# A change to a kernel

A Trainium2 kernel in Tile. Each change is traced through the code before it is run; then its result is given, and at the end why.

## The inputs

From the reference program:

~~~python
D_MODEL = 1024
BATCH = 1
SEQ = 512
DEPTH = 1
MIX_WIDTH = D_MODEL
GMLP_WIDTH = MIX_WIDTH // 2
RWKV_WIDTH = MIX_WIDTH - GMLP_WIDTH
HEAD_DIM = 64
GMLP_HEADS = GMLP_WIDTH // HEAD_DIM
RWKV_HEADS = RWKV_WIDTH // HEAD_DIM
CHUNK = 128
DECAY_LORA = 32
ICLR_LORA = 32
GATE_LORA = 96
RWKV_PROJ = 3 * RWKV_WIDTH + DECAY_LORA + ICLR_LORA + GATE_LORA
IN_WIDTH = 2 * GMLP_WIDTH + RWKV_PROJ
N_GROUPS = 4
EXPERTS_PER_GROUP = 8
N_EXPERTS = N_GROUPS * EXPERTS_PER_GROUP
TOP_K = 2
EXPERT_HIDDEN = 512
MOE_BLOCK = 128
RMS_EPS = 1e-6
LN_EPS = 1e-5
GN_EPS = 64e-5
DEPTH_2 = 2
PLE_DIM = 256
N_EVEN = (DEPTH_2 + 1) // 2
N_ODD = DEPTH_2 // 2
SSD_HEADS = 16
SSD_HEAD_DIM = 64
SSD_INNER = SSD_HEADS * SSD_HEAD_DIM
SSD_GROUPS = 2
SSD_HPG = SSD_HEADS // SSD_GROUPS
SSD_STATE = 128
SSD_CONV = 4
SSD_CHUNK = 128
SSD_XBC = SSD_INNER + 2 * SSD_GROUPS * SSD_STATE
SC_DIM = 1024
SC_CONV = 3
MIX_IN = SSD_INNER + SSD_XBC + SSD_HEADS + 3 * SC_DIM
MIX_OUT = SSD_INNER + SC_DIM
def setup_inputs(seed=0):
    out = dict(first_inputs(seed))
    for name, value in second_inputs(seed + 1).items():
        if name != "x":
            out[name + "_2"] = value
    return out
def setup_inputs(seed=0):
    import zlib
    import numpy as np
    out = dict(_drawn_inputs(seed))
    spreads = {}
    factors = {'ada_b': 4.974,
     'norm1_g': 3.462,
     'gmlp_ln_w': 7.621,
     'gmlp_ln_b': 29.05,
     'gmlp_bs': 3.46,
     'rwkv_w2': 6.962,
     'rwkv_a0': 2.727,
     'rwkv_k_k': 26.138,
     'rwkv_k_a': 5.449,
     'rwkv_gn_w': 27.071,
     'rwkv_gn_b': 46.335,
     'norm2_g': 3.524,
     'router_group_b': 8.0,
     'router_expert_b': 22.628,
     'ssd_conv_b_2': 8.0,
     'ssd_d_2': 4.399,
     'ssd_norm_w_2': 29.595,
     'b_qkv_2': 8.0,
     'attn_sinks_2': 8.0,
     'b_o_2': 5.052,
     'b_ple_gate_2': 8.0}
    for name, (base, spread) in spreads.items():
        noise = np.random.default_rng([zlib.crc32(name.encode()), seed]).standard_normal(out[name].shape)
        drawn = base * np.exp(spread * noise) if base else spread * noise
        out[name] = jnp.asarray(drawn.astype(out[name].dtype))
    for name, factor in factors.items():
        out[name] = (out[name] * factor).astype(out[name].dtype)
    return out
~~~

## The kernel

This version passes the check below. Parts that the changes do not touch are left out, as marked.

~~~python
import math
from contextlib import ExitStack
from itertools import zip_longest
import numpy as np
import concourse.bass as bass
import concourse.tile as tile
from concourse import mybir
F32 = mybir.dt.float32
F32R = mybir.dt.float32r
BF16 = mybir.dt.bfloat16
I32 = mybir.dt.int32
U32 = mybir.dt.uint32
AF = mybir.ActivationFunctionType
OP = mybir.AluOpType
AX = mybir.AxisListType
PSUM = bass.MemoryType.PSUM
T = 512
WT = 1024
D = 1024
DC = D // 128
E05 = math.exp(-0.5)
ALPHA = 4.0 ** 0.25
PV = {}
_pv_n = 0
def _pv(name, cols):
    global _pv_n
    PV[name] = (_pv_n, cols)
    _pv_n += cols
# ... lines 29 to 36 left out
NPV = _pv_n
_zr = 1024
WIN_GROUPS = [np.arange(_zr + 1536, _zr + 1664), np.arange(_zr + 1568, _zr + 1696)]
# ... lines 40 to 43 left out
WOUT_A = 6
def k_split(n, kk=8):
    return [min(WT // n, kk - k) for k in range(0, kk, WT // n)]
def pack_cols(w, groups):
    out = []
    for g in groups:
        k = 0
        for kt in k_split(len(g), w.shape[0] // 128):
            out.append(w[k * 128:(k + kt) * 128][:, g].reshape(kt, 128, len(g)).transpose(1, 0, 2).reshape(128, -1))
            k += kt
    return np.concatenate(out, axis=1)
CONST = {}
def _const_array(which):
# ... lines 57 to 59 left out
    row = lambda v: np.broadcast_to(np.asarray(v, np.float32)[None, :], (128, len(v)))
    if which == "c0":
        parts = [("ident", (p == q)), ("ones", np.ones((128, 128))), ("su", (p <= q))]
    elif which == "c1":
        parts = [
            ("bd", (p // 64 == q // 64)),
            ("i64", (ph == q64)),
            ("mu64", (ph < q64)),
            ("mui64", (ph <= q64)),
        ]
        for s in (2, 4, 8, 16, 32):
            parts.append((f"lv{s}", (ph // (2 * s) == q64 // (2 * s)) & (ph % (2 * s) >= s) & (q64 % (2 * s) < s)))
        parts.append(("lv1", ph // 2 == q64 // 2))
        parts.append(("cstart", np.broadcast_to(np.arange(T)[None, :] % 64 != 0, (128, T))))
# ... lines 74 to 87 left out
    for name, a in parts:
        CONST[name] = (which, n, a.shape[1])
        n += a.shape[1]
    return np.concatenate([np.asarray(a, np.float32) for _, a in parts], axis=1)
CONSTS = {n: _const_array(n) for n in ("c0", "c1", "c2", "c3")}
QPERM = np.concatenate([np.arange(64 * h, 64 * h + 64) for c_ in range(2) for i_ in range(4)
# ... lines 94 to 97 left out
    def pv(v):
        return np.asarray(v).reshape(-1, 128).T
# ... lines 100 to 145 left out
class Core:
    def __init__(self, tc, ctx, A):
        self.tc, self.nc, self.A, self.ctx = tc, tc.nc, A, ctx
        nc = self.nc
        pool = lambda **k: ctx.enter_context(tc.tile_pool(**k))
        self.cp = pool(name="cp", bufs=1)
        self.psx = None
        self.pvt = self.cp.tile([128, NPV], F32, name="pvt")
        nc.sync.dma_start(self.pvt, A["pv"])
        self.cst = {}
        self.const("c0", self.cp)
    def const(self, n, pool):
        self.cst[n] = pool.tile([128, CONSTS[n].shape[1]], F32, name="cst_" + n)
        self.nc.sync.dma_start(self.cst[n], self.A[n])
    def c(self, n):
        w, o, m = CONST[n]
        return self.cst[w][:, o:o + m]
    def pv(self, n, i=None):
        o, m = PV[n]
        return self.pvt[:, o:o + m] if i is None else self.pvt[:, o + i:o + i + 1]
    def open_x(self):
        self.xs = ExitStack()
        self.xp = self.xs.enter_context(self.tc.tile_pool(name="xp", bufs=1, side="right", reuse_waits="tile"))
        self.x = self.xp.tile([128, DC, T], F32, name="x")
    def close_x(self):
        self.xs.close()
    def banks(self, **n):
        if self.psx:
            self.psx.close()
        self.psx = ExitStack()
        self.ctx.push(self.psx)
        self.psp = {k: self.psx.enter_context(self.tc.tile_pool(name="ps_" + k, bufs=v, space=PSUM))
                    for k, v in n.items()}
    def weights(self, es, raw, hi, lo):
        self.raw, self.hip, self.lop = ([es.enter_context(self.tc.tile_pool(name=n, bufs=b, reuse_waits="tile"))]
                                        for n, b in (("raw", raw), ("hip", hi), ("lop", lo)))
    def mm(self):
        return self.psp["mm"].tile([128, T], F32, name="mm")
    def aux(self, tag="aux"):
        return self.psp[tag].tile([128, T], F32, name=tag)
    def wtile(self, pools, dt, name):
        return pools[0].tile([128, WT], dt, name=name)
    def load(self, src, kt, n):
        r = self.wtile(self.raw, F32, "raw")
        self.nc.sync.dma_start(r[:, :kt * n].rearrange("p (k n) -> p k n", k=kt), src)
        return r, kt, n
    def conv(self, r, kt, n):
        nc = self.nc
        m = kt * n
        hi, lo = self.wtile(self.hip, F32R, "whi"), self.wtile(self.lop, F32R, "wlo")
        nc.scalar.activation(hi[:, :m], r[:, :m], AF.Copy)
        nc.vector.tensor_tensor(lo[:, :m], r[:, :m], hi[:, :m], op=OP.subtract)
        return [(hi[:, i * n:(i + 1) * n], lo[:, i * n:(i + 1) * n]) for i in range(kt)]
    def prep(self, src, kt, n):
        return self.conv(*self.load(src, kt, n))
    def prep_cols(self, w, c0, n, k0=0, kn=None):
        kn = kn or w.shape[0] // 128
        per = WT // n
        out = []
        k = k0
        while k < k0 + kn:
            kt = min(per, k0 + kn - k)
            out += self.prep(w[k * 128:(k + kt) * 128, c0:c0 + n].rearrange("(k p) n -> p k n", p=128), kt, n)
            k += kt
        return out
    def mm3(self, ps, w, xh, xl, start, stop):
        nc = self.nc
        h, l = w
        nc.tensor.matmul(ps, h, xh, start=start, stop=False)
        nc.tensor.matmul(ps, h, xl, start=False, stop=False)
        nc.tensor.matmul(ps, l, xh, start=False, stop=stop)
    def split(self, src, xh, xl):
        self.nc.scalar.activation(xh, src, AF.Copy)
        self.nc.vector.tensor_tensor(xl, src, xh, op=OP.subtract)
    def linear(self, ws, x, evac, k_outer=False):
        n = ws[0][0].shape[1]
        nm = n // 128
        K = len(ws)
# ... lines 224 to 237 left out
    def rsqrt(self, v, r0, tmp=None):
        nc = self.nc
        nc.scalar.activation(r0, v, AF.Abs_reciprocal_sqrt)
        if tmp is None:
            nc.vector.tensor_tensor(v, v, r0, op=OP.mult)
            nc.vector.scalar_tensor_tensor(v, v, -0.5, r0, op0=OP.mult, op1=OP.mult)
        else:
            nc.scalar.activation(tmp, r0, AF.Square)
            nc.vector.scalar_tensor_tensor(v, v, -0.5, tmp, op0=OP.mult, op1=OP.mult)
        nc.vector.scalar_tensor_tensor(r0, v, 1.5, r0, op0=OP.add, op1=OP.mult)
        return r0
class Weave:
    HOP = 0.15
    def __init__(self):
        self.now, self.done, self.tasks, self.beats, self.free = 0.0, set(), [], [], dict(v=0.0, a=0.0)
    def add(self, name, gen, after=(), pace=None, lead=0.0):
        self.tasks.append(dict(name=name, gen=gen, after=set(after), ready=None, pace=pace, lead=lead))
    def beat(self, gen, start, period):
        self.beats.append([start, period, gen])
    def then(self, ops):
        at = self.now
        for op in ops.split():
            at = max(at + self.HOP, self.free[op[0]]) + float(op[1:])
            self.free[op[0]] = at
        return at + self.HOP if ops else at
    def run(self, until=None):
        while any(t["name"] == until for t in self.tasks) if until else self.tasks:
# ... lines 265 to 272 left out
            for t in can:
                if t["ready"] is None:
                    t["ready"] = self.now
            t = min(can, key=lambda t: t["ready"] - (t["lead"] if t["ready"] <= self.now else 0.0))
            self.now = max(self.now, t["ready"])
            r = next(t["gen"], None)
            if r is None:
                self.tasks.remove(t)
                self.done.add(t["name"])
# ... lines 282 to 288 left out
    def end(self):
        for b in self.beats:
            for _ in b[2] or ():
                pass
def rms(K, t, xs, out):
    nc, c = K.nc, K.c
    ss = K.aux()
    for k in range(DC):
        sq = t(k % 2)
        nc.scalar.activation(sq, xs[k], AF.Square)
        nc.tensor.matmul(ss, c("ones"), sq, start=(k == 0), stop=(k == DC - 1))
    v = t(2)
    nc.vector.tensor_scalar(v, ss, 1.0 / D, 1e-6, op0=OP.mult, op1=OP.add)
    r = K.rsqrt(v, t(3), t(0))
    for k in range(DC):
        nc.vector.tensor_tensor(out(k), xs[k], r, op=OP.mult)
def modulate(K, xs, gname, mod, sh, sc, out):
    nc = K.nc
    G = K.cp.tile([128, DC], F32, name="nG")
    nc.vector.scalar_tensor_tensor(G, mod[:, sc * 8:sc * 8 + 8], 1.0, K.pv(gname), op0=OP.add, op1=OP.mult)
    for k in range(DC):
        xn = out(k)
        sk = mod[:, sh * 8 + k:sh * 8 + k + 1]
        if k % 2:
            nc.scalar.activation(xn, xs[k], AF.Identity, scale=G[:, k:k + 1], bias=sk)
        else:
            nc.vector.tensor_scalar(xn, xs[k], G[:, k:k + 1], sk, op0=OP.mult, op1=OP.add)
        yield xn
def first(K, dbg):
    tc, nc, A = K.tc, K.nc, K.A
    K.banks(mm=2, aux=2, inv=1, ix=1, it=1, seq=1)
    es = ExitStack()
    K.weights(es, 3, 3, 3)
    pool = lambda **k: es.enter_context(tc.tile_pool(**k))
    act = pool(name="act", bufs=8)
    er = ExitStack()
    rw = er.enter_context(tc.tile_pool(name="rw", bufs=1))
    rw2 = er.enter_context(tc.tile_pool(name="rw2", bufs=3))
    rt_ = ExitStack()
    rt = rt_.enter_context(tc.tile_pool(name="rt", bufs=2))
    t = lambda n: rt.tile([128, T], F32, name="s_" + n, bufs=2)
# ... lines 330 to 333 left out
    for h in range(2):
        for i in range(4):
            k = 4 * h + i
            xt = act.tile([128, T], F32, name="xl")
            nc.sync.dma_start(xt, A["xT"][128 * k:128 * k + 128, :])
            xin.append(xt)
    mod = K.cp.tile([128, 48], F32, name="mod")
    def ada_rows(c0):
        ps = [K.mm(), K.mm()]
# ... lines 343 to 348 left out
        row = K.wtile(K.lop, F32, "wlo")
        for i in range(2):
            nc.scalar.activation(row[:1, i * 512:(i + 1) * 512], ps[i][:1], AF.Copy)
        pt = K.aux()
        for i in range(8):
            nc.tensor.matmul(pt[:, i:i + 1], row[:1, i * 128:(i + 1) * 128], c("ones")[:1, :1], start=True, stop=True)
        o = c0 // 128
        nc.vector.tensor_tensor(mod[:, o:o + 8], pt[:, :8], pv("ada_b")[:, o:o + 8], op=OP.add)
    def ada_steps(c0, n=WT):
        acc = K.wtile(K.lop, F32, "wlo") if n == WT else rw.tile([128, n], F32, name="acc")
# ... lines 359 to 365 left out
        ps = K.aux()
# ... lines 367 to 376 left out
    for xn in modulate(K, xin, "norm1_g", mod, 0, 1, lambda k: nt_(k % 2)):
        xh = act.tile([128, T], F32R, name="xh")
        xl = act.tile([128, T], F32R, name="xl")
# ... lines 380 to 384 left out
    def win(g):
        n = len(WIN_GROUPS[g])
        ws, o = [], off[g]
        for kt in k_split(n):
            ws += K.prep(A["w_in"][:, o:o + kt * n].rearrange("p (k n) -> p k n", k=kt), kt, n)
            o += kt * n
        return ws
    def wout(m):
        if m < 8:
            o = m * WOUT_A * 128
            return K.prep(A["w_out_a"][:, o:o + WOUT_A * 128].rearrange("p (k n) -> p k n", k=WOUT_A), WOUT_A, 128)
        m -= 8
        return K.prep(A["w_out_b"][m * 128:(m + 1) * 128, None, :], 1, 1024)
# ... lines 398 to 400 left out
    AHEAD = 2
    def take():
        while todo and len(made) < AHEAD + 1:
            made.append(todo.pop(0)())
        return made.pop(0)
    omm = rw.tile([128, 14], F32, name="omm")
    o = PV["mu_l0"][0]
    nc.vector.tensor_scalar(omm, pvt[:, o:o + 14], -1.0, 1.0, op0=OP.mult, op1=OP.add)
    oka = rw.tile([128, 4], F32, name="oka")
    nc.vector.tensor_scalar(oka, pv("k_a"), -1.0, 1.0, op0=OP.mult, op1=OP.add)
    def shift(ps, out, name, i):
        col = PV[name][0] + i
        nc.scalar.activation(out, ps, AF.Copy, scale=omm[:, col - o:col - o + 1])
        nc.vector.scalar_tensor_tensor(out[:, 1:], ps[:, :T - 1], pvt[:, col:col + 1], out[:, 1:],
                                       op0=OP.mult, op1=OP.add)
    wa2 = rw.tile([64, 512], F32, name="wa2")
    nc.gpsimd.dma_start(wa2, A["wa2"])
    g2 = rw.tile([128, 512], F32, name="g2")
    nc.gpsimd.memset(g2[:32], 0.0)
    nc.gpsimd.dma_start(g2[32:], A["g2"])
    lx = rw.tile([128, T], F32, name="lx")
    lg = rw.tile([128, T], F32, name="lg")
    ps = [K.mm(), K.mm()]
# ... lines 424 to 431 left out
    Z = {}
    yT = {}
    keep = lambda n: rw2.tile([128, T], F32, name="q_" + n)
    def lin_pair(j):
        for m in range(3):
            ws = take()
            ps = K.mm()
            for k in range(8):
                K.mm3(ps, ws[k], *h[k], start=(k == 0), stop=(k == 7))
                if k < 7:
                    yield (0.64, "", "a0.95 v1.13") if k == 0 else (0.64, "")
            o = rt.tile([128, T], F32, name="z_" + "rkv"[m])
            shift(ps, o, ("mu_r", "mu_k", "mu_v")[m], j)
            Z[j, m] = o
            yield (0.64, "", "a0.57 v0.66") if m < 2 else (0.64, "a0.57 v0.66")
    c8 = lambda t: t.rearrange("p (c t) -> p c t", t=64)
    HS = (slice(0, 64), slice(64, 128))
    CC = [slice(i * 64, (i + 1) * 64) for i in range(8)]
    mb = lambda n, w=8: c(n)[:, None, :].to_broadcast([128, w, 64])
    ST = {}
    def prod(l, r, same=False, bank="aux"):
        ps = K.aux(bank)
        for cc in CC:
            for s in HS:
                nc.tensor.matmul(ps[s, cc], l[s, cc], r[s] if same else r[s, cc], start=True, stop=True)
        return ps
    def tok(src, o):
        ps = K.aux()
        for cc in CC:
            for s in HS:
                nc.tensor.matmul(ps[s, cc], src[s, cc], c("i64")[s], start=True, stop=True)
        nc.scalar.activation(o, ps, AF.Copy)
        return o
    def rwkv_a(j):
        r, k, v = Z[j, 0], Z[j, 1], Z[j, 2]
        js = slice(j * 128, (j + 1) * 128)
        ps = K.aux()
        nc.tensor.matmul(ps, wa2[:32, js], lx[:32], start=True, stop=True)
        sg = t("sg")
        nc.scalar.activation(sg, ps, AF.Sigmoid, bias=pv("w0", j))
        yield 0.43, "", "a1.85"
        ps = K.aux()
        nc.tensor.matmul(ps, wa2[32:64, js], lx[32:64], start=True, stop=True)
        a = t("a")
        nc.scalar.activation(a, ps, AF.Sigmoid, bias=pv("a0", j))
        kk = t("kk")
        nc.vector.tensor_scalar(kk, k, pv("k_k", j), None, op0=OP.mult)
        sq = t("kt")
        nc.scalar.activation(sq, kk, AF.Square)
        yield 0.43, "a0.57 v0.4 a0.52"
        cs = t("cs")
        nc.vector.tensor_tensor_scan(cs, c("cstart"), sg, 0.0, op0=OP.mult, op1=OP.add)
        dm = t("dm")
        nc.vector.tensor_tensor(c8(dm), c8(cs), c8(cs)[:, :, 31:32].to_broadcast([128, 8, 64]), op=OP.subtract)
        fc = rw2.tile([128, 8], F32, name="q_fc")
        nc.vector.tensor_tensor(fc[:, :7, None], c8(dm)[:, :7, 63:64], c8(cs)[:, 1:, 31:32], op=OP.add)
        nc.vector.tensor_tensor(sg, dm, sg, op=OP.subtract)
        ps = K.aux()
# ... lines 490 to 500 left out
        art = rw2.tile([128, 8, 2, 64], F32, name="q_art")
        nc.vector.tensor_tensor(kk, kk, ri, op=OP.mult)
        nc.vector.tensor_tensor(bt, kk, a, op=OP.mult)
        nc.vector.tensor_tensor(art[:, :, 1, :], c8(r), c8(e1), op=OP.mult)
        nc.vector.tensor_tensor(bt, bt, e1i, op=OP.mult)
        nc.vector.scalar_tensor_tensor(art[:, :, 0, :], c8(kk), -1.0, c8(ep), op0=OP.mult, op1=OP.mult)
        yield 0, "a1.8 a0.52 v0.66 v0.66 v0.6 v0.6 v0.6 v0.66 v0.66", "a1.8 a0.52 a0.52 a0.1"
        btt = tok(bt, keep("btt"))
        yield 1.28, "", "a0.5"
        nt = rw.tile([128, T], F32, name="s_nt", bufs=2)
        arb = keep("arb")
        def within(src, oa, orr):
            for hf in range(2):
                ps = K.aux()
                pq = ps.rearrange("p (c u t) -> p c u t", c=4, u=2)
                for ci in range(4):
                    ch = hf * 4 + ci
                    for s in HS:
                        nc.tensor.matmul(ps[s, ci * 128:(ci + 1) * 128], src[s, CC[ch]],
                                         art[s, ch].rearrange("p u t -> p (u t)"), start=True, stop=True)
                fs = slice(hf * 4, hf * 4 + 4)
                nc.vector.tensor_tensor(c8(oa)[:, fs, :], pq[:, :, 0, :], mb("mu64", 4), op=OP.mult)
                nc.vector.tensor_tensor(c8(orr)[:, fs, :], pq[:, :, 1, :], mb("mui64", 4), op=OP.mult)
                yield 1.1, "", "v0.34 v0.34"
        yield from within(bt, nt, arb)
        ST[j] = dict(nt=nt)
        nc.scalar.activation(a, a, AF.Identity, scale=pv("k_a", j), bias=oka[:, j:j + 1])
        k2 = a
# ... lines 529 to 533 left out
        nc.vector.scalar_tensor_tensor(k2, r, pv("r_k", j), k2, op0=OP.mult, op1=OP.mult)
        vt = tok(v, t("sg"))
        yield 1.28, "a0.7 v0.6 v0.6", "v0.66 a0.5"
        ktt = tok(kt, t("dm"))
        yield 1.28, "", "a0.5"
        aak, ark = t("cs"), t("e1")
        yield from within(kt, aak, ark)
        ps = K.aux()
        nc.tensor.matmul(ps, c("bd"), k2, start=True, stop=True)
        bon = keep("bon")
        nc.vector.tensor_tensor(bon, ps, v, op=OP.mult)
        yield 0.85, "", "v0.6"
        S = keep("S")
        nc.scalar.activation(S, prod(ktt, vt), AF.Copy)
        yield 1.28, "", "a0.5"
        U, y1 = keep("U"), rw2.tile([128, T], F32, name="q_y1", bufs=4)
        nc.scalar.activation(U, prod(aak, vt), AF.Copy)
        yield 1.28, "", "a0.5"
        nc.scalar.activation(y1, prod(vt, ark), AF.Copy)
        yield 1.28, "", "a0.5"
        ST[j].update(art=art, bon=bon, btt=btt, S=S, arb=arb, U=U, y1=y1, fc=fc)
    def rwkv_inv(j):
        nt = ST[j]["nt"]
        X, XT = rw.tile([128, T], F32, name="s_X"), keep("XT")
        nc.vector.tensor_tensor(c8(XT), c8(nt), mb("lv1"), op=OP.mult)
        nc.vector.tensor_tensor(c8(XT), c8(XT), mb("i64"), op=OP.add)
        ps = prod(nt, c("i64"), same=True, bank="inv")
        nc.vector.tensor_tensor(c8(X), c8(ps), mb("lv1"), op=OP.mult)
        nc.vector.tensor_tensor(c8(X), c8(X), mb("i64"), op=OP.add)
        yield 1.28, "v0.6 v0.6"
        px, pt = K.aux("ix"), K.aux("it")
        for o, i in ((px, X), (pt, XT)):
            for s in HS:
                nc.tensor.matmul(o[s], c("i64")[s], i[s], start=True, stop=False, skip_group_check=True)
        def grow(o, l, r, last):
            for cc in CC:
                for s in HS:
                    nc.tensor.matmul(o[s, cc], l[s, cc], r[s, cc], start=False, stop=last, skip_group_check=True)
        for sz in (2, 4, 8, 16, 32):
            ps = prod(nt, X, bank="inv")
            P = rw.tile([128, T], F32, name="s_P")
            nc.vector.tensor_tensor(c8(P), c8(ps), mb(f"lv{sz}"), op=OP.mult)
            yield 1.28, "v0.6"
            if sz < 32:
                grow(px, XT, P, sz == 16)
                nc.scalar.activation(X, px, AF.Copy)
                yield 1.28, "", "a0.48"
            grow(pt, P, XT, sz == 32)
            nc.scalar.activation(XT, pt, AF.Copy)
            yield 1.28, "a0.48"
        ST[j]["XT"] = XT
    def rwkv_seq(j):
        q = ST[j]
        art, btt, S, U, XT, fc = q["art"], q["btt"], q["S"], q["U"], q["XT"], q["fc"]
        for ch in range(8):
            cc = CC[ch]
            if ch:
                pc = CC[ch - 1]
                ps = K.aux("seq")
                for s in HS:
                    nc.tensor.matmul(ps[s, :64], art[s, ch, 0, :], S[s, pc], start=True, stop=True)
                nc.vector.tensor_tensor(U[:, cc], ps[:, :64], U[:, cc], op=OP.add)
                yield 0.15, "v0.2"
            ps = K.aux("seq")
            for s in HS:
                nc.tensor.matmul(ps[s, :64], XT[s, cc], U[s, cc], start=True, stop=True)
            nc.scalar.activation(U[:, cc], ps[:, :64], AF.Copy)
            yield 0.15, "a0.3"
            if ch < 7:
                ps = K.aux("seq")
                for s in HS:
                    nc.tensor.matmul(ps[s, :64], btt[s, cc], U[s, cc], start=True, stop=True)
                if ch:
                    nc.vector.tensor_tensor(S[:, cc], S[:, cc], S[:, pc], op=OP.add)
                nc.vector.tensor_scalar(S[:, cc], S[:, cc], fc[:, ch:ch + 1], None, op0=OP.mult)
                nc.vector.scalar_tensor_tensor(S[:, cc], ps[:, :64], fc[:, ch:ch + 1], S[:, cc],
                                               op0=OP.mult, op1=OP.add)
                yield 0.15, "v0.2", "v0.3"
    def rwkv_out(j):
# ... lines 613 to 615 left out
        py = K.aux()
        for ch in range(8):
            cc = CC[ch]
            for s in HS:
                if ch:
                    nc.tensor.matmul(py[s, cc], S[s, CC[ch - 1]], art[s, ch, 1, :], start=True, stop=False)
                nc.tensor.matmul(py[s, cc], U[s, cc], arb[s, cc], start=(ch == 0), stop=True)
            if ch % 2:
                yield 0.64, ""
        y = q["y1"]
        nc.vector.tensor_tensor(y, py, y, op=OP.add)
        ps = K.aux()
# ... lines 628 to 630 left out
        sq = rw.tile([128, T], F32, name="o_sq")
        nc.scalar.activation(sq, y, AF.Square)
        ps = K.aux()
        nc.tensor.matmul(ps, c("bd"), sq, start=True, stop=True)
        nc.vector.tensor_scalar(sq, ps, 1.0 / 64, 64e-5, op0=OP.mult, op1=OP.add)
        ri = K.rsqrt(sq, rw.tile([128, T], F32, name="o_ri"))
# ... lines 637 to 640 left out
        ps = K.aux()
        nc.tensor.matmul(ps, g2[:, js], lg, start=True, stop=True)
        nc.vector.tensor_tensor(y, y, ps, op=OP.mult)
    vn = []
    def gmlp_v(q):
        wv = take()
        for b in range(4):
            ps = K.mm()
            bs = slice(b * 128, (b + 1) * 128)
            for k in range(8):
                xh, xl = h[k]
                wh, wl = wv[k]
                nc.tensor.matmul(ps[:, :256], xh[:, bs], wh, start=(k == 0), stop=False)
                nc.tensor.matmul(ps[:, :256], xl[:, bs], wh, start=False, stop=False)
                nc.tensor.matmul(ps[:, :256], xh[:, bs], wl, start=False, stop=(k == 7))
                if k % 2:
                    yield 0.64, ""
            if q == 0:
                vn.append(rw.tile([128, 512], F32, name="vn", bufs=4))
# ... lines 660 to 663 left out
            st = rw2.tile([128, 6], F32, name="gst")
            nc.vector.bn_stats(st, v)
            ag = rw2.tile([128, 2], F32, name="gag")
            nc.vector.bn_aggr(ag, st)
            sd = rw2.tile([128, 1], F32, name="gsd")
            nc.vector.tensor_scalar(sd, ag[:, 1:2], 1e-5, None, op0=OP.add)
            rs = K.rsqrt(sd, rw2.tile([128, 1], F32, name="grs"))
            nc.vector.tensor_scalar(v, v, ag[:, 0:1], rs, op0=OP.subtract, op1=OP.mult)
    gm = []
    def gmlp_u():
# ... lines 674 to 681 left out
        for i in range(2):
            w3 = wsT[i].rearrange("p (h t) -> p h t", t=128)
            nc.gpsimd.dma_start(w3, A["gmlp_wsT"][:, 4 * i:4 * i + 4, :])
            nc.vector.tensor_tensor(w3, w3, c("su")[:, None, :].to_broadcast([128, 4, 128]), op=OP.mult)
        bst = t("kt")
        bs_ = A["gmlp_bs"]
# ... lines 688 to 691 left out
        for m in range(4):
# ... lines 693 to 707 left out
            nc.vector.tensor_tensor(g.rearrange("p (b t) -> p b t", b=4), pm.rearrange("p (b t) -> p b t", b=4),
                                    bst[:, None, m * 128:(m + 1) * 128].to_broadcast([128, 4, 128]), op=OP.add)
            nc.vector.tensor_tensor(g, g, u, op=OP.mult)
            gm.append(g)
# ... lines 712 to 714 left out
    def fin(i, y):
        xh = act.tile([128, T], F32R, name="xh")
        xl = act.tile([128, T], F32R, name="xl")
        K.split(y, xh, xl)
        yT[i] = (xh, xl)
    def add_x(m, ps):
        nc.vector.scalar_tensor_tensor(K.x[:, m, :], ps, mod[:, 16 + m:17 + m], K.x[:, m, :], op0=OP.mult, op1=OP.add)
    def out_a():
        for m in range(8):
            ws = take()
            ps = K.mm()
            for k in range(WOUT_A):
                K.mm3(ps, ws[k], *yT[k], start=(k == 0), stop=(k == WOUT_A - 1))
                yield (0.64, "", "a0.95 v1.13") if k == 0 else (0.64, "")
            add_x(m, ps)
    w = Weave()
    for n in DENSE:
        after = [DENSE[i - 1] for i in [DENSE.index(n)] if i] + dict(L2=["A0"], L3=["A1"], u=["A3"]).get(n, [])
# ... lines 733 to 755 left out
    K.banks(mm=4, aux=4)
    K.ss = K.aux()
    sqs = []
    def square():
        nc.tensor.matmul(K.ss, c("ones"), sqs[0], start=(len(done) == 0), stop=(len(done) == 7))
        done.append(sqs.pop(0))
    done = []
    for m in range(8):
        ps = K.mm()
# ... lines 765 to 770 left out
        sqs.append(rw.tile([128, T], F32, name="o_sq" if m % 2 else "o_ri"))
# ... lines 772 to 774 left out
    K.mod = mod
# ... lines 776 to 779 left out
DENSE = ["L0", "L1", "L2", "v0", "L3", "v1", "u"]
LEAD = dict(A=2.0, I=0.0, Q=6.0, O=0.0)
PACE = dict(L0=0.64, L1=2.0, L2=1.6, v0=2.0, L3=2.0, v1=1.6, u=1.4, out=0.8)
BIG = 1.0e6
SLOTS = 2 * T
BLK = 96
MORE = 10
def moe(K, dbg):
    tc, nc, A = K.tc, K.nc, K.A
    c, pv, mod = K.c, K.pv, K.mod
    ET = mybir.EngineType
    K.mid = K.ctx.enter_context(tc.tile_pool(name="mid", bufs=1))
    es = ExitStack()
    K.weights(es, 6, 7, 7)
    pool = lambda **k: es.enter_context(tc.tile_pool(reuse_waits="tile", **k))
    mo = pool(name="mo", bufs=1)
    mo2 = pool(name="mo2", bufs=2)
    xsort = mo.tile([128, DC, SLOTS + BLK], F32, name="xsort")
# ... lines 798 to 801 left out
    rwt = mo.tile([128, DC, 36], F32, name="rwt")
    nc.gpsimd.dma_start(rwt, A["rw"].rearrange("(k p) n -> p k n", p=128))
    rbt = mo.tile([128, 1], F32, name="rbt")
    nc.gpsimd.dma_start(rbt[:36], A["rb"])
    one16, bef16 = mo.tile([128, 128], BF16, name="one16"), mo.tile([128, 128], BF16, name="bef16")
    nc.scalar.activation(one16, c("ones"), AF.Copy)
    nc.scalar.activation(bef16, c("before"), AF.Copy)
    gate0 = A["moe_gate"][0].rearrange("(p k) n -> p k n", p=128)
    def weights(name, e):
        src = A["moe_" + name][e]
        if len(src.shape) == 3:
            src = src.rearrange("o k n -> (o k) n")
        src = src.rearrange("(p k) n -> p k n", p=128)
        kt = WT // src.shape[2]
        hs = []
        for k in range(0, src.shape[1], kt):
            hs += K.prep(src[:, k:k + kt, :], kt, src.shape[2])
        return hs
    raw0 = [K.load(gate0[:, k:k + 2, :], 2, 512) for k in range(0, 8, 2)]
    er = ExitStack()
    rt = er.enter_context(tc.tile_pool(name="rt", bufs=1, reuse_waits="tile"))
    h2 = rt.tile([128, DC, T], F32, name="h2")
    ps_l = K.mm()
    v = rt.tile([128, T], F32, name="n0")
    nc.vector.tensor_scalar(v, K.ss, 1.0 / D, 1e-6, op0=OP.mult, op1=OP.add)
    r = K.rsqrt(v, rt.tile([128, T], F32, name="n1"), rt.tile([128, T], F32, name="n2"))
    G = mo.tile([128, DC], F32, name="nG")
# ... lines 829 to 834 left out
    LT = rt.tile([36, T], F32, name="LT")
# ... lines 836 to 839 left out
    L = rt.tile([128, 4, 36], F32, name="L")
    nc.vector.tensor_copy(L.rearrange("p b n -> p (b n)"), ps_l[:, :144])
    for b in range(4):
        ht = rt.tile([128, D], F32, name="ht", bufs=2)
        for q in range(2):
            ps = K.aux()
            for i in range(4):
                nc.tensor.transpose(ps[:, i * 128:(i + 1) * 128], h2[:, 4 * q + i, b * 128:(b + 1) * 128], c("ident"))
            nc.scalar.activation(ht[:, q * 512:(q + 1) * 512], ps, AF.Copy)
        nc.sync.dma_start(h2d[b * 128:(b + 1) * 128, :], ht)
    n = [0]
    def sm(shape, dt=F32, p=None):
        n[0] += 1
        return (p or rt).tile([128] + shape, dt, name=f"r{n[0]}")
    V = nc.vector
    io = lambda name, m: c(name)[:, None, :].to_broadcast([128, 4, m])
    bc = lambda a, m: a[:, :, None].to_broadcast([128, 4, m])
    def first_max(x, m, iob):
        mx, eq, mn, oh = sm([4]), sm([4, m]), sm([4]), sm([4, m])
        V.tensor_reduce(mx, x, axis=AX.X, op=OP.max)
        V.tensor_tensor(eq, x, bc(mx, m), op=OP.is_equal)
        V.tensor_tensor(eq, eq, io(iob, m), op=OP.mult)
        V.tensor_reduce(mn, eq, axis=AX.X, op=OP.min)
        V.tensor_tensor(oh, io(iob, m), bc(mn, m), op=OP.is_equal)
        return mx, oh
# ... lines 865 to 872 left out
    pr, sel = sm([4, 4, 8]), sm([4, 8])
    V.tensor_tensor(pr, el, og[:, :, :, None].to_broadcast([128, 4, 4, 8]), op=OP.mult)
    V.tensor_reduce(sel, pr.rearrange("p b g e -> p b e g"), axis=AX.X, op=OP.add)
    m1, o1 = first_max(sel, 8, "io8b")
# ... lines 877 to 887 left out
    E = [E2[:, 0], E2[:, 1]]
    for i, o in enumerate((o1, o2)):
        V.tensor_tensor(E[i].rearrange("p b (g e) -> p b g e", g=4), og[:, :, :, None].to_broadcast([128, 4, 4, 8]),
                        o[:, :, None, :].to_broadcast([128, 4, 4, 8]), op=OP.mult)
    Es = sm([4, 32], BF16)
    V.tensor_tensor(Es, E[0], E[1], op=OP.add)
    ps_r = K.aux()
    rk3 = ps_r.rearrange("p (b e) -> p b e", e=32)
    nc.tensor.matmul(ps_r[:, :128], bef16, Es.rearrange("p b e -> p (b e)"), start=True, stop=False,
                     skip_group_check=True)
    for b in range(4):
        nc.tensor.matmul(rk3[:, b + 1:5, :], one16, Es[:, b:b + 1, :].to_broadcast([128, 4 - b, 32]), start=False,
                         stop=(b == 3), skip_group_check=True)
    ps_c = ps_r[:, 128:160]
    cnt, st, zero32 = sm([32], p=mo), sm([32], p=mo), sm([32])
# ... lines 903 to 908 left out
    rks, tmp, pos = sm([4, 32]), sm([2, 4, 32]), sm([2, 4])
    both = lambda x: x[:, None, :, :].to_broadcast([128, 2, 4, 32])
    V.tensor_tensor(rks, rk3[:, :4, :], st[:, None, :].to_broadcast([128, 4, 32]), op=OP.add)
    V.tensor_tensor(tmp, E2, both(rks), op=OP.mult)
    V.tensor_reduce(pos, tmp, axis=AX.X, op=OP.add)
# ... lines 914 to 921 left out
    for i in range(2):
        B = sm([4, 8])
        V.tensor_tensor(B, c("io16")[:, None, :8].to_broadcast([128, 4, 8]), bc(pbf[:, i, :], 8), op=OP.is_equal)
        V.tensor_tensor(B, B, bc(c("tok"), 8), op=OP.mult)
        for b in range(4):
            R = rt.tile([128, 128], F32, name="R", bufs=3)
# ... lines 928 to 940 left out
    for i in range(2):
        for b in range(4):
            R = rt.tile([128, 128], F32, name="R", bufs=3)
            V.tensor_scalar(R[:, :BLK], c("io128")[:, :BLK], rank[:, i, b:b + 1], None, op0=OP.is_equal)
            B = rt.tile([128, 64], F32, name="B2", bufs=3)
# ... lines 946 to 948 left out
    def rows_of(ps, m, mk):
        f, yi, w = mk("f", [m]), mk("yi", [m], I32), mk("w", [m])
        f, yi, w, ps = f[:BLK], yi[:BLK], w[:BLK], ps[:BLK]
        V.tensor_scalar(f, ps[:, :m], 0.5, BIG, op0=OP.is_lt, op1=OP.mult)
        V.tensor_tensor(f, f, ps[:, :m], op=OP.add)
        V.tensor_scalar(yi, f, -1.0, None, op0=OP.add)
        V.tensor_copy(w, ps[:, m:2 * m])
        return yi, w
# ... lines 957 to 960 left out
    x0 = [mo.tile([128, DC, BLK], F32R, name=n_) for n_ in ("x0h", "x0l")]
# ... lines 962 to 975 left out
    K.ple = tc.dram_tile([2, D, T], F32, name="ple")
    for i in range(2):
        p = rt.tile([128, 2, T], F32, name="p")
        nc.sync.dma_start(p, A["pT"][i].rearrange("(k p) t -> p k t", p=128))
        ph, pl = rt.tile([128, 2, T], F32R, name="ph"), rt.tile([128, 2, T], F32R, name="pl")
        K.split(p, ph, pl)
        wp = [K.prep(A["w_ple"][i][k * 128:(k + 1) * 128, None, :], 1, D)[0] for k in range(2)]
        for m in range(8):
# ... lines 984 to 987 left out
            o = rt.tile([128, T], F32, name="po", bufs=2)
            nc.scalar.activation(o, ps, AF.Copy)
            nc.sync.dma_start(K.ple[i, ms, :], o)
    nx, qe, qs = sm([32], p=mo), sm([32], p=mo), sm([32], p=mo)
# ... lines 992 to 1001 left out
    E = E32
    er.close()
    wk = pool(name="wk", bufs=2)
    def lin(ps, xh, xl, ww, n0=0):
        for k in range(len(ww)):
            wh, wl = ww[k]
            wh, wl = wh[:, n0:n0 + 512], wl[:, n0:n0 + 512]
            nc.tensor.matmul(ps, xh[:, k, :], wh, start=(k == 0), stop=False)
            nc.tensor.matmul(ps, xl[:, k, :], wh, start=False, stop=False)
            nc.tensor.matmul(ps, xh[:, k, :], wl, start=False, stop=(k == len(ww) - 1))
    def gated(e, start, wg=None):
        if start is None:
            xh, xl = x0
        else:
            xh = wk.tile([128, DC, BLK], F32R, name="exh")
            xl = wk.tile([128, DC, BLK], F32R, name="exl")
# ... lines 1018 to 1020 left out
        g = wk.tile([BLK, 512], F32, name="eg")
# ... lines 1022 to 1025 left out
    def turned(g):
        gv = g.rearrange("p (f k) -> p k f", k=4)
        pt = K.aux()
        for k in range(4):
            nc.tensor.transpose(pt[:, k * BLK:(k + 1) * BLK], gv[:, k, :], c("ident")[:BLK, :BLK])
        hh = wk.tile([128, 4, BLK], F32R, name="ehh")
        hl = wk.tile([128, 4, BLK], F32R, name="ehl")
        K.split(pt[:, :4 * BLK].rearrange("p (k t) -> p k t", k=4), hh, hl)
        return hh, hl
    def down(e, hh, hl, yi, w):
        wd = weights("down", e)
        y = wk.tile([BLK, D], F32, name="ey")
        for q in range(2):
            pd = K.aux()[:BLK]
            lin(pd, hh, hl, wd, q * 512)
            nc.scalar.activation(y[:, q * 512:(q + 1) * 512], pd, AF.Copy, scale=w)
        nc.gpsimd.indirect_dma_start(out=yd, out_offset=bass.IndirectOffsetOnAxis(ap=yi, axis=0),
                                     in_=y, in_offset=None, bounds_check=2 * T - 1, oob_is_err=False)
    def overflow(total):
        eo = ExitStack()
        ov = eo.enter_context(tc.tile_pool(name="ov", bufs=1))
        om = lambda n, shape, dt=F32: ov.tile([128] + shape, dt, name="o_" + n)
# ... lines 1048 to 1077 left out
        ps = K.aux()
        for i in range(2):
            for b in range(4):
                R, B = om("R", [BLK]), om("B", [32])
# ... lines 1082 to 1122 left out
    K.r = K.xp.tile([128, T], F32, name="r3")
    for b in range(4):
# ... lines 1125 to 1127 left out
        for q in range(2):
# ... lines 1129 to 1136 left out
            sq = wk.tile([128, 4, 128], F32, name="eg")
# ... lines 1138 to 1140 left out
        v = wk.tile([128, 128], F32, name="cv")
# ... lines 1142 to 1144 left out
HALVES = (slice(0, T // 2), slice(T // 2, T))
class LayerNorm:
    def __init__(self, K, t):
        self.K, self.t = K, t
        self.s, self.q = t("s"), t("q")
        self.n = [0, 0]
    def add(self, x, half=None):
# ... lines 1152 to 1165 left out
        K, nc = self.K, self.K.nc
# ... lines 1167 to 1177 left out
    def apply(self, x, half, g, b, xh, xl):
        nc = self.K.nc
        sl = HALVES[half]
        x, xh, xl = x[:, sl], xh[:, sl], xl[:, sl]
        nc.vector.tensor_tensor(x, x, self.m, op=OP.subtract)
        nc.vector.tensor_tensor(x, x, self.r, op=OP.mult)
        nc.vector.tensor_scalar(x, x, g, b, op0=OP.mult, op1=OP.add)
        self.K.split(x, xh, xl)
def second(K, out, dbg=None):
# ... lines 1187 to 1190 left out
    rows = K.mid.tile([128, 304], F32, name="rows2")
# ... lines 1192 to 1195 left out
    act = es.enter_context(tc.tile_pool(name="act", bufs=16, reuse_waits="tile"))
    pair = lambda: (act.tile([128, T], F32R, name="xh"), act.tile([128, T], F32R, name="xl"))
    eb = ExitStack()
    fp = eb.enter_context(tc.tile_pool(name="fn", bufs=1, reuse_waits="tile"))
# ... lines 1200 to 1212 left out
    sp = eb.enter_context(tc.tile_pool(name="ssd", bufs=1, reuse_waits="tile"))
    sp2 = eb.enter_context(tc.tile_pool(name="ssd2", bufs=2, reuse_waits="tile"))
    t1 = lambda n, m=T: sp.tile([128, m], F32, name="s_" + n)
    t2 = lambda n, m=T: sp2.tile([128, m], F32, name="s2_" + n)
    def group(c0, n=256):
        return K.prep_cols(A["w_mix"], c0, n)
    xf, Bf, Cf = [None] * 8, [None] * 2, [None] * 2
    def ev_conv(m):
        def ev(i, ps):
            j = m + i
            o = sp.tile([128, T], F32, name=f"s_xbc{j}")
# ... lines 1224 to 1240 left out
    wdh, wdl = sp.tile([128, 128], F32R, name="wdh"), sp.tile([128, 128], F32R, name="wdl")
    K.split(wdr, wdh, wdl)
    ps = K.mm()
# ... lines 1244 to 1248 left out
    ps = K.mm()
    for b in range(4):
        nc.tensor.transpose(ps[:, b * 16:(b + 1) * 16], dtT[:16, b * 128:(b + 1) * 128], c("ident")[:16, :16])
    u = sp.tile([128, 4, 16], F32, name="d_u")
    V.tensor_tensor(u, ps[:, :64].rearrange("p (b h) -> p b h", b=4), dtb[:, None, :].to_broadcast([128, 4, 16]), op=OP.add)
    sm = lambda n: sp.tile([128, 4, 16], F32, name="d_" + n)
# ... lines 1255 to 1274 left out
    ps = K.aux()
# ... lines 1276 to 1278 left out
    ps = K.aux()
# ... lines 1280 to 1285 left out
    ps = K.aux()
# ... lines 1287 to 1315 left out
    def ssd(b, g):
        bs = slice(b * 128, (b + 1) * 128)
        hs = slice(g * 8, g * 8 + 8)
        px = K.aux()
# ... lines 1320 to 1325 left out
        ps = K.aux()
# ... lines 1327 to 1329 left out
        row = sp.tile([128, 8, 128], F32, name="s2_row")
        nc.scalar.dma_start(row, bass.AP(tensor=ard.tensor, offset=ard.offset + (b * 16 + g * 8) * 128,
                                         ap=[[0, 128], [128, 8], [1, 128]]))
        M = sp.tile([128, 8, 128], F32, name="s2_M")
# ... lines 1334 to 1341 left out
        py = K.aux()
# ... lines 1343 to 1373 left out
        def ev(i, ps, m0):
            m = m0 + i
            sg = t2("cv")
            nc.scalar.activation(sg, ps, AF.Silu)
            V.tensor_tensor(xf[m], xf[m], sg, op=OP.mult)
            sq = t2("cv")
            nc.scalar.activation(sq, xf[m], AF.Square)
            if "a" not in acc:
                acc["a"] = t1("v")
                V.tensor_copy(acc["a"], sq)
            else:
                V.tensor_tensor(acc["a"], acc["a"], sq, op=OP.add)
# ... lines 1386 to 1388 left out
        ps = K.aux()
# ... lines 1390 to 1401 left out
    lp = es.enter_context(tc.tile_pool(name="lp", bufs=1, reuse_waits="tile"))
    lp2 = es.enter_context(tc.tile_pool(name="lp2", bufs=2, reuse_waits="tile"))
    lt = lambda n: lp.tile([128, T], F32, name="l_" + n)
    lt2 = lambda n: lp2.tile([128, T], F32, name="l2_" + n)
    def cols(ws, m):
        return [(a[:, m * 128:(m + 1) * 128], b[:, m * 128:(m + 1) * 128]) for a, b in ws]
    def residual(ws, ys, m0, ln=None, scale=ALPHA, bias=None, k_outer=False):
        K.linear(ws, ys, lambda i, ps: add_to(m0 + i, ps, None, ln, scale, bias), k_outer)
    def add_to(m, ps, half, ln, scale, bias):
        sl = slice(0, T) if half is None else HALVES[half]
        x, ps = K.x[:, m, sl], ps[:, sl]
        if bias is not None:
            nc.scalar.activation(x, x, AF.Identity, scale=scale, bias=pv(bias, m))
            V.tensor_tensor(x, x, ps, op=OP.add)
        elif scale == 1.0:
            V.tensor_tensor(x, x, ps, op=OP.add)
        else:
            V.scalar_tensor_tensor(x, x, scale, ps, op0=OP.mult, op1=OP.add)
        if ln:
            ln.add(K.x[:, m, :], half)
# ... lines 1422 to 1434 left out
    def linear_halves(ws, xs):
        ps = [K.mm() for _ in ws]
        for hs in HALVES:
            for k in range(DC):
                for p, w in zip(ps, ws):
                    K.mm3(p[:, hs], w[k], xs[k][0][:, hs], xs[k][1][:, hs], start=(k == 0), stop=(k == DC - 1))
        return ps
    def ffn_ple(i, xs, last):
        wg, wu, wd = A["w_ffn_gate"][i], A["w_ffn_up"][i], A["w_ffn_down"][i]
        ln = LayerNorm(K, lt)
# ... lines 1445 to 1449 left out
                def ev(j, ps):
                    pp[j] = ps
                def fin(j):
                    sg, h = lt2("sg"), lt2("h")
                    nc.scalar.activation(sg, pp["g", j], AF.Silu)
                    V.tensor_tensor(h, sg, pp["u", j], op=OP.mult)
                    hid.append(pair())
                    K.split(h, *hid[-1])
# ... lines 1458 to 1488 left out
        for m, ps in enumerate(linear_halves([cols(w, j) for w in (gate(0), gate(1)) for j in range(2)], xs)):
# ... lines 1490 to 1500 left out
    ap = eq.enter_context(tc.tile_pool(name="at", bufs=1, reuse_waits="tile"))
    ap2 = eq.enter_context(tc.tile_pool(name="at2", bufs=2, reuse_waits="tile"))
    K.const("c3", ap)
    K.banks(mm=2, sc=2, pt=2, po=2)
    q = ap.tile([128, DC, T], F32, name="q")
    kk = ap.tile([128, 2, T], F32, name="kk")
    vv = ap.tile([128, 4, 256], F32, name="vv")
# ... lines 1508 to 1511 left out
        ps = K.mm()
# ... lines 1513 to 1521 left out
    def attend(kc, b):
# ... lines 1523 to 1527 left out
        for s in range(2):
            hs = slice(s * 64, s * 64 + 64)
            for i0 in (0, 2):
# ... lines 1531 to 1535 left out
                P = lt2("sg").rearrange("p (i n) -> p i n", i=2)
                m = ap2.tile([128, 2], F32, name="pm")
# ... lines 1538 to 1541 left out
                nm, es_, sm_ = (ap2.tile([128, 2], F32, name=n_) for n_ in ("pn", "pe", "ps"))
# ... lines 1543 to 1557 left out
                PT = lt2("h")
# ... lines 1559 to 1570 left out
    def queries(kc):
        for g in range(2):
            m0 = kc * 4 + 2 * g
            K.linear(K.prep_cols(A["w_qkv"], m0 * 128, 256), xs,
                     lambda m, ps: nc.scalar.activation(q[:, m0 + m, :], ps, AF.Identity, bias=pv("b_q", m0 + m)))
    os_ = []
    def attended(kc):
        for b in range(4):
            attend(kc, b)
        for m in range(4 * kc, 4 * kc + 4):
            os_.append(pair())
            K.split(q[:, m, :], *os_[-1])
# ... lines 1583 to 1588 left out
    K.banks(mm=4, aux=4)
# ... lines 1590 to 1596 left out
def model(tc, A, out):
    with ExitStack() as ctx:
        K = Core(tc, ctx, A)
        first(K, None)
        moe(K, None)
        second(K, out)
def kernel(**inputs):
# ... lines 1604 to 1607 left out
    for name, a in lay_out(inputs).items():
        arrays[f"in_{name}_dram"] = a
        A[name] = nc.dram_tensor(f"in_{name}_dram", a.shape, mybir.dt.from_np(a.dtype), kind="ExternalInput").ap()
    out = nc.dram_tensor("out_0_dram", (D, T), F32, kind="ExternalOutput").ap()
# ... lines 1612 to 1616 left out
~~~

## The check

Each version is built for the chip and then run in the instruction-level simulator with its race detector on. The run must end, and the outputs must be finite and agree with the reference within bounds. A version can fail by a data race, a semaphore race, a deadlock, NaN or inf, wrong values, a read of memory that it has not written, or a refusal by the build. The simulator fills memory that was never written with NaN and refuses most reads of bytes that still belong to an earlier tile. Tile gives a tile its slot at its first write; tiles of one tag take their slots in the order in which the code first writes them, while other ready work may be reordered; a deadlock over slots is found when the kernel is built.

## Change 1, to the kernel above

~~~diff
--- before.py
+++ after.py
@@ -457,9 +457,12 @@
         return ps
     def tok(src, o):
         ps = K.aux()
+        lo, hi = HS
+        nc.tensor.matmul(ps[hi, CC[0]], src[hi, CC[0]], c("i64")[hi], start=True, stop=True)
+        for i in range(1, 8):
+            nc.tensor.transpose(ps[:, CC[i]], src[hi, (i - 1) * 64:(i + 1) * 64], c("i64")[hi])
         for cc in CC:
-            for s in HS:
-                nc.tensor.matmul(ps[s, cc], src[s, cc], c("i64")[s], start=True, stop=True)
+            nc.tensor.transpose(ps[lo, cc], src[lo, cc], c("i64")[lo])
         nc.scalar.activation(o, ps, AF.Copy)
         return o
     def rwkv_a(j):
~~~

### Trace

1. The diff has one hunk, in `tok(src, o)`.
 - `lo, hi = HS` names partitions 0-63 and 64-127.
 - One matmul is issued from `src[hi, 0:64]` into `ps[64:128, 0:64]`.
 - Seven transposes, i = 1..7, go from `src[hi, (i-1)*64:(i+1)*64]` into `ps[:, CC[i]]`.
 - Eight transposes go from `src[lo, cc]` into `ps[lo, cc]`, replacing the sixteen interleaved 64x64 matmuls.
 - The bank is still one `aux` tile [128, 512] F32, or 2 KiB. Pools, tags and the evacuation are unchanged.

2. Shapes. For i = 1, `src[hi, 0:128]` is [64, 128], `c("i64")[hi]` is [64, 64], and the output `ps[:, 64:128]` is [128, 64]. With `out = in.T @ identity` that gives 128 output partitions and 64 columns. For i = 7 the source is columns 384:512, the tile's end, so nothing runs past it. The lo transposes are [64, 64] to [64, 64]. All operands are F32 in SBUF with a PSUM output, and stationary and identity start at the same partition (64 or 0). The kernel already has a non-square transpose, `gv[:, k, :]` [96, 128] with `c("ident")[:BLK, :BLK]`. No operand is illegal.

3. Is the identity correct on the upper half? `i64` is `(ph == q64)`. The lines defining `ph` and `q64` are left out, but the removed lines used `c("i64")[s]` for s = hi in the same role, with both operands on partitions 64-127. The new reads use that same block, loaded by the same constant DMA.

4. Values, with the instructions taken one after another. The first matmul puts the transpose of `src[hi, 0:64]` in `ps[hi, 0:64]`.
 - i = 1: partitions 0-63 of columns 64:128 receive the transpose of `src[hi, 0:64]`, which is not wanted. Partitions 64-127 receive that of `src[hi, 64:128]`, which is wanted.
 - i = 4: partitions 64-127 receive chunk 4, and partitions 0-63 hold chunk 3 of the upper head.
 - i = 7: the upper part is chunk 7, and the lower part is chunk 6.
 
 The lo loop then rewrites `ps[lo, cc]` for all eight chunks. In order, every one of the 128x512 elements ends with the value the removed loop gave.

5. Do the accumulate bits disturb this? The first matmul has `start=True, stop=True`. An fp32 transpose is a single write with no partial sum carried from another instruction. Clearing bits leaves data alone, and no group is open in this bank. The suspicion closes.

6. Is the overwrite in step 4 ordered? The seven wide transposes read partitions 64-127, hence row groups 2 and 3 of the array. They write PSUM quadrants 0-3. The lo transposes read partitions 0-63, row groups 0 and 1, and write quadrants 0 and 1 of the same bank. The last wide instruction (i = 7) writes `ps[0:128, 448:512]`. The next one on TensorE is `nc.tensor.transpose(ps[lo, 0:64], src[lo, 0:64], ...)`. It occupies disjoint array rows, so its weight load can be pulled ahead and both can stream together. The Trainium skill's tensor-engine page states that matmuls of distinct row groups run concurrently, starts about 4 ns apart. Its PSUM page states that two TensorE writes from different row tiles of one tiling mode into one bank × quadrant raise `PSUM_COLLISION`, with error at four or more fp32 columns per matmul. Here each writes 64 columns.

7. Does anything separate them? Both belong to the one `ps` from `K.aux()`, both are TensorE instructions, and no other engine's access stands between them. Tile leaves two TensorE instructions in queue order only, and across row tiles that order is not enough. Completion in program order does not keep two streams from touching one bank in the same cycle. No line closes the question.

8. Did the removed loop have this overlap? For s = lo it used rows 0-63 and wrote quadrants 0-1; for s = hi it used rows 64-127 and wrote quadrants 2-3. Row tile and output quadrants matched, so the two row tiles shared a bank but never a quadrant. `prod`, `within`, `grow` and `rwkv_seq` keep the same pairing. The wide output `ps[:, CC[i]]` is what breaks it.

9. Remaining places. The first hi matmul and the wide transposes share row tile 64-127, so they do not conflict across row tiles. `nc.scalar.activation(o, ps, AF.Copy)` reads the whole tile, so its dependency covers all sixteen writes. The next `K.aux()` user waits for that read. No slot count changes, so no deadlock arises, and every byte of `ps` is written before the read.

10. Weighing. Shapes, sources and sequential values hold. The one fault is step 6: the upper row tile's wide transposes and the lower row tile's transposes write quadrants 0 and 1 of one bank with nothing between them. It is first met in `tok(bt, keep("btt"))` of the first `rwkv_a`. The forecast is a data race in the form of a PSUM bank conflict. The remaining chance of passing is that the detector does not model concurrent row tiles, in which case the ordered values come out correct.

Verdict before the run: it fails with a data race (chance of passing: 20 in 100).

### Result

The version failed with a data race.

~~~text
PsumBankConflict: PSUM bank conflict (core 0): PE WRITE(aux_574) and the earlier PE WRITE(aux_574) both use PSUM bank 2, partitions 0-31, and nothing orders them: the earlier instruction is PE instruction #239 and engine PE is only synchronized with PE instructions through #211. PSUM collision: two Tensor Engine matmuls from different row tiles (stationary operands at SBUF partitions 64 and 0, tiling mode 64x128) write the same PSUM bank quadrant (partitions 0-127 and 0-63) without ordering. The PE array runs different row tiles of one tiling mode concurrently; on trn2 this is NRT error 1004 (PSUM_COLLISION) at 4 or more fp32 columns per matmul and silently wrong sums at 1-2 columns.
Prior Instruction I-582 :  PE Matmult out=[dt.float32@aux_574_set+448:[[512, 128], [1, 64]]] in=[dt.float32@cst_c1_101_set+77952:[[1216, 64], [1, 64]], dt.float32@s_bt_530_set+33152:[[512, 64], [1, 128]]] start_tensor_calc=True stop_tensor_calc=True is_transpose=True tile_size=(64, 128) tile_position=(64, 0) 
Current Instruction I-583 :  PE Matmult out=[dt.float32@aux_574_set:[[512, 64], [1, 64]]] in=[dt.float32@cst_c1_101_set+128:[[1216, 64], [1, 64]], dt.float32@s_bt_530_set:[[512, 64], [1, 64]]] start_tensor_calc=True stop_tensor_calc=True is_transpose=True tile_size=(64, 64) tile_position=(0, 0) 
~~~

## Trying a fix

Step 6 found it: I-582 (row tile 64) writes partitions 0-127 of `aux_574`, and I-583 (row tile 0) writes 0-63, unordered. Each hi transpose must write only `ps[hi]`; its lower output is unwanted anyway, and swapping the loops would overwrite lo.

~~~diff
--- before.py
+++ after.py
@@ -461,5 +461,5 @@
         nc.tensor.matmul(ps[hi, CC[0]], src[hi, CC[0]], c("i64")[hi], start=True, stop=True)
         for i in range(1, 8):
-            nc.tensor.transpose(ps[:, CC[i]], src[hi, (i - 1) * 64:(i + 1) * 64], c("i64")[hi])
+            nc.tensor.transpose(ps[hi, CC[i]], src[hi, CC[i]], c("i64")[hi])
         for cc in CC:
             nc.tensor.transpose(ps[lo, cc], src[lo, cc], c("i64")[lo])
~~~

Upper transposes now read rows 64-127 and write quadrants 2-3, while lower ones read rows 0-63 and write quadrants 0-1, so the two row tiles share no bank quadrant. All 16 blocks of `ps` are still written once before `nc.scalar.activation`, and slot counts stay. The new risk is a 64x64 transpose whose output starts at partition 64, a form not printed elsewhere; the kept matmul already uses that position, so the risk is small. Chance of passing: 90 in 100.

The patched version was refused by the build.

~~~text
DOES NOT COMPILE: (Matmult: I-576)Source Kernel "kernel:"File "kernel.py",line 463 [INTERNAL_ERROR] [NCC_IBIR151] PSUM partition on transpose matrix multiplication outputs must be 0, got partition 64 instead!
[cut]
~~~

### A second try, on top of the first

The first cause stands, but the patch fell short: before any run, the build refused the patched line with NCC_IBIR151, as I-576 is a transpose whose PSUM output starts at partition 64 and must start at 0. `ps[hi, CC[i]]` starts at 64. The wide form satisfied that rule by starting at 0, and so spilled into quadrants 0-1, where the lo row tile writes. Within this one bank a hi transpose therefore either breaks the partition rule or covers the lo quadrants. A repair can reach partitions 64-127 alone with an identity matmul, as the change's own `ps[hi, CC[0]]` line shows. A second aux tile for the wide outputs would also do, at the price of another bank and evacuation. The eight lo transposes start at partition 0 and stay. The message is cut after `got partition 64 instead!`.

~~~diff
--- before.py
+++ after.py
@@ -461,5 +461,5 @@
         nc.tensor.matmul(ps[hi, CC[0]], src[hi, CC[0]], c("i64")[hi], start=True, stop=True)
         for i in range(1, 8):
-            nc.tensor.transpose(ps[hi, CC[i]], src[hi, CC[i]], c("i64")[hi])
+            nc.tensor.matmul(ps[hi, CC[i]], src[hi, CC[i]], c("i64")[hi], start=True, stop=True)
         for cc in CC:
             nc.tensor.transpose(ps[lo, cc], src[lo, cc], c("i64")[lo])
~~~

Upper chunks use the matmul form that the passing kernel used, at partitions 64-127, so NCC_IBIR151 has no object there; the lo transposes start at partition 0. The row tiles write disjoint quadrants, which closes the collision. Accumulate bits are cleared per quadrant and nothing accumulates in `ps`. The remaining risk is the lo transposes, not yet shown to pass the whole check: the first run stopped at the first of them. Their shapes and values hold, so it weighs little. Chance of passing: 94 in 100.

The patched version passed the check.

The run confirms that the build takes the lo transposes beside the hi matmuls and that the whole check passes; the patched version was not run on a chip. The patch cures the fault: each row tile writes its own two quadrants, with no wait added. It gives up the seven wide transposes, so that only the lower half is still transposed. No other printed place needs the same repair. The second aux tile for the wide outputs was not run.

## Why change 1 failed

The Trainium skill's PSUM page gives the deciding rule: two TensorE writes from different row tiles of one tiling mode into one bank × quadrant can collide when only queue order stands between them. The message reports this for columns 448:512 and 0:64, so disjoint columns do not help. Before the change, `ps[s, cc]` was written from `src[s, cc]`, so the row tile and the output quadrants always matched.

The second rule comes from the build's message: a transpose's PSUM output must start at partition 0. A matmul against the same identity has no such limit, as `ps[hi, CC[0]]` shows.

A chip would be harmed too: at 64 fp32 columns the skill page and the message both give error 1004. This version on a chip: not run.

The trace in hindsight. The forecast of the trace was right. Step 6 decided it, and step 8 correctly explained why the old loop was safe. Step 2's "No operand is illegal" holds for the wide form, whose output starts at partition 0; the first try's transpose into `ps[hi, CC[i]]` was refused for its start at 64.

One side remark in step 9 is false: `K.banks(mm=2, aux=2, ...)` gives the `aux` tag two slots, so the next `K.aux()` tile can take the other slot, and only the tile that reuses this slot waits for the read. The verdict does not rest on it.

The recount holds: 1 + 7 + 8 = 16 writes, and the i = 7 source ends at column 512. The result settles step 10's doubt: the detector does model concurrent row tiles. Step 3 noted that the definitions of `ph` and `q64` are left out and rested on the removed lines' use of the same block instead; the verdict did not need the definitions. That the overwritten values come out right in order (step 4) was not run to the end; the patched version, which passed, has no such overwrite.

To carry over. When a matmul or transpose gets other source partitions or other output partitions, for example by being widened, compare its stationary row tile and its output quadrants with those of neighbouring TensorE writes to the same bank. Queue order does not protect a quadrant of one bank written from two row tiles of one tiling mode, even at different columns. When it is narrowed again, check where its output may start: a transpose's PSUM output has to start at partition 0, while that of the F32 matmul against the same identity need not.
